# A change to a kernel

A Trainium2 kernel in raw Bass. Each change is traced through the code before it is run; then its result is given, and at the end why.

## The inputs

From the reference program:

~~~python
D_MODEL = 1024
BATCH = 1
SEQ = 256
DEPTH = 2
F32 = jnp.float32
EPS = 1e-6
NEG = -1e30
FORCE = 1e9
D_MIX = D_MODEL
D_LRU = D_MIX // 4
D_ATT = D_MIX // 2
D_CONV = D_MIX - D_LRU - D_ATT
LRU_BLOCKS = 4
LRU_BW = D_LRU // LRU_BLOCKS
LRU_CONV_W = 4
LRU_C = 8.0
HEAD_DIM = 64
N_HEADS = D_ATT // HEAD_DIM
N_KV = 2
GQA = N_HEADS // N_KV
KV_W = N_KV * HEAD_DIM
ROPE_THETA = 10000.0
CMP_LEN = 32
CMP_STRIDE = 16
CMP_HID = 256
SLC_LEN = 64
SLC_TOPN = 16
WINDOW = 512
Q_BLOCK = 128
CONV_K = 31
MOE_GROUPS = 4
MOE_EXPERTS = 4
MOE_TOPK = 2
MOE_HID = 512
IN_SIZES = [D_LRU, D_LRU, D_ATT, KV_W, KV_W, KV_W, KV_W, KV_W, KV_W, 3 * N_HEADS, 2 * D_CONV]
IN_COLS = sum(IN_SIZES)
kernel_name = 'hybrid_rglru_nsa_conformer_hmoe_adaln'
~~~

The reference program's inputs, by name, type and shape:

~~~text
x: float32 [1, 256, 1024]
c: float32 [1, 1024]
positions: int32 [1, 256]
ada_w: float32 [2, 1024, 6144]
ada_b: float32 [2, 6144]
norm1_g: float32 [2, 1024]
norm2_g: float32 [2, 1024]
w_in: float32 [2, 1024, 2328]
lru_conv_w: float32 [2, 4, 256]
lru_conv_b: float32 [2, 256]
lru_wa: float32 [2, 4, 64, 64]
lru_ba: float32 [2, 256]
lru_wx: float32 [2, 4, 64, 64]
lru_bx: float32 [2, 256]
lru_lambda: float32 [2, 256]
cmp_k_w1: float32 [2, 2048, 256]
cmp_k_w2: float32 [2, 256, 64]
cmp_v_w1: float32 [2, 2048, 256]
cmp_v_w2: float32 [2, 256, 64]
cmp_pos_k: float32 [2, 32, 64]
cmp_pos_v: float32 [2, 32, 64]
cnv_dw_w: float32 [2, 31, 256]
cnv_dw_b: float32 [2, 256]
cnv_ln_g: float32 [2, 256]
cnv_ln_b: float32 [2, 256]
out_norm_g: float32 [2, 1024]
w_out: float32 [2, 1024, 1024]
moe_rg_w: float32 [2, 1024, 4]
moe_rg_b: float32 [2, 4]
moe_re_w: float32 [2, 4, 1024, 4]
moe_re_b: float32 [2, 4, 4]
moe_w_gate: float32 [2, 4, 4, 1024, 512]
moe_w_up: float32 [2, 4, 4, 1024, 512]
moe_w_down: float32 [2, 4, 4, 512, 1024]
final_norm_g: float32 [1024]
~~~

## The kernel

This version passes the check below. Parts that the changes do not touch are left out, as marked.

~~~python
import numpy as np
import concourse.bass as bass
from concourse import mybir
from contextlib import ExitStack
P = 128
D = 1024
S = 256
TT = S // P
L = 2
KD = D // P
D_LRU, D_ATT, D_CONV = 256, 512, 256
HD, NH, NKV = 64, 8, 2
GQA = NH // NKV
CMP_LEN, CMP_STRIDE, CMP_HID = 32, 16, 256
NCMP = (S - CMP_LEN) // CMP_STRIDE + 1
LRU_W, CONV_K = 4, 31
NG, NE, FH = 4, 4, 512
EPS = 1e-6
NEG = -1e30
THETA = 10000.0
# ... lines 21 to 27 stand in the diff
def layout(fields):
# ... lines 29 to 57 left out
    put("iota", np.tile(p + 1, (P, 1)))
# ... lines 59 to 85 left out
class Waits:
    def __init__(self):
        self.n, self.turn, self.per, self.start = {}, None, {}, {}
    def __call__(self, name, by=1):
        self.n[name] = self.n.get(name, 0) + by
        return self.now(name)
    def now(self, name):
        if self.turn is None:
            return self.n[name]
        return self.turn * self.per[name] + self.n[name]
    def loop(self, turn, per):
        self.turn, self.per, self.start = turn, per, dict(self.n)
    def end(self, turns):
        for name, n in self.n.items():
            if n != self.start.get(name, 0):
# ... lines 101 to 119 stand in the diff
def place(l, name):
# ... lines 121 to 127 stand in the diff
        def sb(name, shape, dt=f32):
            return ctx.enter_context(nc.sbuf_tensor(name, shape, dt))
        def sems(names, prefix=""):
            return {n: ctx.enter_context(nc.semaphore(prefix + n)) for n in names}
# ... lines 132 to 134 left out
        x = sb("x", [P, TT, D])
        xn = sb("xn", [P, TT, D])
        hT = sb("hT", [P, KD, S])
# ... lines 138 to 144 stand in the diff
        sc = sb("sc", [P, KD])
# ... lines 146 to 154 left out
        gates = sb("gates", [P, TT, NH, 3])
# ... lines 156 to 164 stand in the diff
        mx = sb("mx", [P, NH, 4])
# ... lines 166 to 168 left out
        we = sb("we", [P, TT, NE])
        rt = sb("rt", [P, 256])
        flag = sb("flag", [1, 2], i32)
        sel = sb("sel", [P, TT, P])
        selT = sb("selT", [P, TT, P])
        wslot = sb("wslot", [P, NE])
        gcur = sb("gcur", [P, 8])
# ... lines 176 to 184 stand in the diff
        otmp = hT[:, 6:8, :].rearrange("p a b -> p (a b)")
        scmp = hT[:, 4, 0:NH * NCMP]
# ... lines 187 to 197 left out
        bank = [ctx.enter_context(nc.psum_tensor(f"bank{i}", [P, 512], f32)) for i in range(8)]
        opsum = bank[6:8]
        q = sems(SEMS + PASS_SEMS)
        second = [sems(PASS_SEMS, f"second{l}_") for l in range(L)]
        loaded = [ctx.enter_context(nc.semaphore(f"loaded{i}")) for i in range(NSLOT)]
        loaded2 = [[ctx.enter_context(nc.semaphore(f"second{l}_loaded{i}")) for i in range(3)] for l in range(L)]
        def C(name, rows=P):
            return const[:rows, CONST[name][0]:CONST[name][1]]
        def W(l, name):
            return param[l][:, PARAM[name][0]:PARAM[name][1]]
        def abank(k):
            return bank[(k - 1) % 3]
        def dbank(k):
            return bank[3 + (k - 1) % 3]
        ident, ones = C("ident"), C("ones")
# ... lines 213 to 216 left out
        def k3(ap, k):
            return ap.rearrange("p (k n) -> p k n", k=k)
# ... lines 219 to 225 stand in the diff
                return m[name], value
            return m[name], turn * TURNS[name] + (value - back * TURNS[name])
        @block.tensor
        def _(pe):
            n = Waits()
            mm = nc.tensor.matmul
# ... lines 232 to 239 left out
            def proj_tok(b, l, name, c0, width):
                w = k3(slot_of(l, name)[:, :], KD) if name != "win" else \
                    k3(slot_of(l, name)[:, 0:KD * (C_WIN[1] - C_WIN[0])], KD)
                for t in range(TT):
                    for k in range(KD):
                        last = mm(b[:, t * width:(t + 1) * width], hT[:, k, t * P:(t + 1) * P],
                                  w[:, k, c0:c0 + width], start=(k == 0), stop=(k == KD - 1))
                return last
# ... lines 248 to 265 stand in the diff
                for k in range(KD):
                    last = mm(b[:, k:k + 1], acc[:, (6 * l + part) % 3, k:D:KD], ones[:, 0:1], start=True, stop=True)
                last.then_inc(q["dve_full"], 1)
            def mod_row(part, l):
                pe.wait_ge(q["acc_ready"], n("acc_ready"))
                pe.wait_ge(q["bias_row"], n("bias_row", 16))
                for h in range(2):
                    b = act_job("row", l, part, h)
# ... lines 274 to 280 stand in the diff
                for j in range(KD // 2):
                    b = act_job("hT", l, norm, j) if j % 2 == 0 else dve_job("hT", l, norm, j)
# ... lines 283 to 286 left out
                    last.then_inc(q["act_full" if j % 2 == 0 else "dve_full"], 1)
# ... lines 288 to 293 left out
            def attention(l, t):
# ... lines 295 to 315 left out
                        nc.tensor.transpose(b[0:NH * NCMP, 0:P], scmp, ident).then_inc(q["act_full"], 1)
# ... lines 317 to 338 left out
                b = dve_job("ocmp", l, t)
# ... lines 340 to 417 stand in the diff
            mod_cols(0, 0)
            mod_cols(0, 1)
            for l in range(L):
                rows_to_hT(l, 0)
                arrived(l, "conv")
                for h in range(2):
                    last = proj_ch(act_job("conv", l, h), l, "conv", h * D_CONV, 2).then_inc(q["act_full"], 1)
# ... lines 425 to 546 left out
                last.then_inc(q["dve_full"], 1)
# ... lines 548 to 550 left out
                mm(b[:, 0:NG], C("tri"), oh[:, 0, :], start=True, stop=True)
                mm(b[:, NG:2 * NG], ones, oh[:, 0, :], start=True, stop=False)
# ... lines 553 to 573 stand in the diff
            A = nc.scalar.activation
            def step(ins):
                return ins.then_inc(q["act_steps"], 1)
            def own():
# ... lines 578 to 586 stand in the diff
            def row_roots():
# ... lines 588 to 591 left out
                A(stat[:, 2:4], stat[:, 0:2], ACT.Sqrt, bias=C("eps"), scale=1.0 / D).then_inc(q["norm_root"], 1)
            def rows_to_hT(norm):
                act.wait_ge(q["modcols"], n("modcols"))
                for j in (0, 2):
                    b = full()
                    for i in range(2):
                        k = 2 * j + i
# ... lines 599 to 632 stand in the diff
            A(sinT[:, :], arena[:, 0:S], ACT.Sin)
            A(cosT[:, :], arena[:, S:2 * S], ACT.Sin).then_inc(q["trig"], 1)
            act.wait_ge(q["lam_a"], n("lam_a"))
            A(ltmp[:, :, 2:4], ltmp[:, :, 0:2], ACT.Exp, scale=-1.0).then_inc(q["lam_e"], 1)
            act.wait_ge(q["lam_w"], n("lam_w"))
            A(ltmp[:, :, 8:10], ltmp[:, :, 4:6], ACT.Ln).then_inc(q["lam_ln"], 1)
            act.wait_ge(q["consts"], 16 * (1 + L))
# ... lines 640 to 646 stand in the diff
                b = full()
                A(cth, b[:, :], ACT.Tanh, scale=0.5).then_inc(q["act_free"], 1)
                evac(xlp[:, :, LRU_W - 1:])
                b = full()
                A(glg, b[:, :], ACT.Gelu_apprx_tanh).then_inc(q["act_free"], 1)
# ... lines 652 to 656 left out
                for i, dst in enumerate((thr, thi)):
                    b = full()
                    for ct in range(2):
                        last = A(dst[:, ct, :], b[:, ct * S:(ct + 1) * S], ACT.Tanh,
                                 bias=lamb[:, l, 2 + 2 * i + ct:3 + 2 * i + ct], scale=0.5)
# ... lines 662 to 679 left out
                A(lrs, b[:, 0:S], ACT.Sqrt, bias=C("eps"), scale=1.0 / D_LRU).then_inc(q["act_free"], 1)
# ... lines 681 to 683 left out
                for ct in range(2):
                    last = A(cacc[:, ct, :], cacc[:, ct, :], ACT.Silu, bias=W(l, "lnb")[:, ct:ct + 1],
                             scale=W(l, "lng")[:, ct:ct + 1])
# ... lines 687 to 692 stand in the diff
                      ACT.Gelu_apprx_tanh).then_inc(q["act_free"], 1)
                evac(kcmp[:, :], NKV * NCMP)
                evac(grow[:, 0:CH])
                evac(grow[:, CH:D])
                for t in range(TT):
                    w = (t + 1) * P
                    act.wait_ge(q["cmp_s"], n("cmp_s"))
                    A(scmp, scmp, ACT.Exp, scale=HD ** -0.5).then_inc(q["cmp_p"], 1)
# ... lines 701 to 715 left out
                for t in range(TT):
# ... lines 717 to 723 stand in the diff
                evac(grow[:, 0:CH])
                evac(grow[:, CH:D])
                act.wait_ge(q["lg_ready"], n("lg_ready"))
# ... lines 727 to 741 stand in the diff
            row_roots()
        @block.vector
        def _(vec):
            n = Waits()
            made = Waits()
            V = nc.vector
            def step(ins, name="dve_steps"):
                made(name)
                return ins.then_inc(q[name], 1)
            def own(name="dve_steps"):
                vec.wait_ge(q[name], made.now(name))
            def do(ins, name="dve_steps"):
                step(ins, name)
                own(name)
            def wait_drained(*key):
# ... lines 757 to 763 stand in the diff
                return V.tensor_scalar(out_, in_, s1, s2, op0, op1)
            def halves(ap):
                return ap.rearrange("p (a b) -> p a b", a=2)
            def modulation(part):
                for h in range(2):
                    name = "ada" + str(2 * part + h)
                    s, before = place(0, name)
                    vec.wait_ge(loaded[s], 16 * (before + 1))
                    w = k3(ring[s][:, :], KD)
                    dst = acc[:, part, h * CH:(h + 1) * CH]
# ... lines 774 to 832 left out
                        do(V.tensor_copy(pT[(i - 2) % 3][:, 0:2 * w], b[:, 0:2 * w]), "dve_free")
# ... lines 834 to 843 left out
                do(V.tensor_tensor(heads(oatt[t]), heads(b[:, :]), weight(0), ALU.mult), "dve_free")
# ... lines 845 to 850 left out
            gsel, own1 = rt[:, 58:60], rt[:, 158:160]
            def select_tokens():
                do(ts(gcur[:, 1:3], gsel, gcur[:, 0:1], None, ALU.is_equal))
                do(V.tensor_tensor(gcur[:, 3:5], gcur[:, 1:3], own1, ALU.mult))
# ... lines 855 to 897 stand in the diff
                for t in range(TT):
                    for h in range(2):
                        b = full()
                        dst = x[:, t, h * CH:(h + 1) * CH]
                        step(V.tensor_tensor(dst, b[:, :], dst, ALU.add), "dve_free")
                vec.wait_ge(m["dve_free"], made.now("dve_free"))
            def credits(m):
                vec.sem_inc(m["dve_free"], 3)
# ... lines 906 to 912 stand in the diff
            vec.wait_ge(q["consts"], 16 * (1 + L))
# ... lines 914 to 954 left out
            for l in range(L):
# ... lines 956 to 961 stand in the diff
                cw = W(l, "ccw").rearrange("p (a b) -> p a b", a=2)
                for j in range(CONV_K):
                    for ct in range(2):
                        if j:
                            vec.wait_ge(q["dve_steps"], made.now("dve_steps") - 1 + (j == CONV_K - 1 and ct))
# ... lines 967 to 1069 left out
                        do(V.tensor_tensor(ropa, b[:, :], grow[:, h * CH:(h + 1) * CH], ALU.mult), "dve_free")
# ... lines 1071 to 1126 left out
                do(V.memset(gcur[:, 0:1], 0.0))
                select_tokens()
# ... lines 1129 to 1134 stand in the diff
                    moe_pass(q, n, made, l, "loop")
                    n.end(NG)
                    made.end(NG)
                more = vec.value_load(flag[0:1, 0:1], min_val=0, max_val=1)
                with vec.If(more > 0):
                    m2, made2 = second[l], Waits()
                    credits(m2)
                    made2("dve_free", 3)
                    def do2(ins, name="dve_steps"):
                        ins.then_inc(m2[name], 1)
                        vec.wait_ge(m2[name], made2(name))
                    do2(V.tensor_copy(gcur[:, 0:1], rt[:, 169:170]))
                    do2(ts(own1, own1, -float(P), None, ALU.add))
                    do2(ts(gcur[:, 1:3], gsel, gcur[:, 0:1], None, ALU.is_equal))
                    do2(V.tensor_tensor(gcur[:, 3:5], gcur[:, 1:3], own1, ALU.mult))
# ... lines 1150 to 1156 stand in the diff
            do(V.reciprocal(stat[:, 4:6], stat[:, 2:4]))
# ... lines 1158 to 1161 left out
        def _(pool):
            made = Waits()
            made("acc_ready", 2)
            def do(ins, name="pool_steps"):
                ins.then_inc(q[name], 1)
                pool.wait_ge(q[name], made(name))
            def modulation(l, part, names, last_use):
                pool.wait_ge(*last_use)
                for h, (ring_l, name) in enumerate(names):
                    s, before = place(ring_l, name)
# ... lines 1172 to 1191 left out
                                   sem_at(q, written["cols", l, 3 + part]))
        @block.sync
        def _(sync):
# ... lines 1195 to 1225 left out
            first, rest = GROUP[:NSLOT], GROUP[NSLOT:]
            for l in range(L):
                head = HEADS[l]
                for i, name in enumerate(head):
                    if l == 0 and i < 2:
                        continue
                    if i >= NSLOT:
                        sync.wait_ge(*sem_at(q, used["head", l, head[i - NSLOT]]))
                    elif l:
                        sync.wait_ge(*sem_at(q, used["loop", l - 1, rest[i]], NG - 1))
                    load(l, name)
                for i, name in enumerate(first):
                    sync.wait_ge(*sem_at(q, used["head", l, head[i - NSLOT]]))
                    load_expert(l, name, 0, loaded[place(l, name)[0]])
                with sync.Fori(0, NG - 1) as g:
                    for name, last in zip(rest, first):
                        sync.wait_ge(*sem_at(q, used["loop", l, last], g))
                        load_expert(l, name, g, loaded[place(l, name)[0]])
                    for name, last in zip(first, rest):
                        sync.wait_ge(*sem_at(q, used["loop", l, last], g))
                        load_expert(l, name, g + 1, loaded[place(l, name)[0]])
                for name, last in zip(rest, first):
                    sync.wait_ge(*sem_at(q, used["loop", l, last], NG - 1))
                    load_expert(l, name, NG - 1, loaded[place(l, name)[0]])
                sync.wait_ge(q["routed"], l + 1)
                full = sync.value_load(flag[0:1, 0:1], min_val=0, max_val=1)
                with sync.If(full > 0):
                    g2 = sync.value_load(flag[0:1, 1:2], min_val=0, max_val=NG - 1)
                    for name in rest:
                        sync.wait_ge(*sem_at(q, used["loop", l, name], NG - 1))
                    for j, name in enumerate(GROUP):
                        if j >= 3:
                            sync.wait_ge(*sem_at(second[l], used["second", l, GROUP[j - 3]]))
                        load_expert(l, name, g2, loaded2[l][j % 3])
                    for name in GROUP[-3:]:
                        sync.wait_ge(*sem_at(second[l], used["second", l, name]))
            for t in range(TT):
                sync.wait_ge(q["out_ready"], t + 1)
                sync.dma_start(out[0, t * P:(t + 1) * P, :], xn[:, t, :]).then_inc(q["stored"], 16)
# ... lines 1265 to 1324 left out
~~~

## The check

Each version is built for the chip and then run in the instruction-level simulator with its race detector on. The run must end, and the outputs must be finite and agree with the reference within bounds. A version can fail by a data race, a semaphore race, a deadlock, NaN or inf, wrong values, a read of memory that it has not written, or a refusal by the build. The simulator fills memory that was never written with NaN and refuses most reads of bytes that still belong to an earlier tile. The race detector takes semaphore waits and drains, with what follows from them, as order. Queue order serves between TensorE's matmuls and transposes, except in the row-tile case below; on another engine it does not order a compute instruction's write after an earlier compute instruction's read, whatever the distance. It also counts as data races, when nothing orders them, two engines on one PSUM bank and 32-partition quadrant, reads included; two matmuls from different row tiles of one tiling mode into one bank and quadrant; and two Pool instructions in which different Q7 cores both read or both write the same 16 partitions, the cores being counted from each operand's start partition. A wait on an engine's compute instruction covers its earlier compute instructions. Most reads of SBUF or PSUM bytes last written under another tensor's name are refused, padding included.

## Change 1, to the kernel above

~~~diff
--- before.py
+++ after.py
@@ -21,7 +21,9 @@
 LP = CMP_LEN * HD // P
 CH = 512
 SLOT = 4096
-NSLOT = 6
+NSLOT = 4
+QT = SLOT // 4
+NQ = 3
 NC6 = 6 * D
 IN_COLS = 2328
 C_CONV, C_LRU, C_Q, C_KV, C_WIN = (1816, 2328), (0, 512), (512, 1024), (1024, 1536), (1536, 1816)
@@ -101,19 +103,23 @@
                 assert n - self.start.get(name, 0) == self.per[name], (name, n - self.start.get(name, 0))
                 self.n[name] += (turns - 1) * self.per[name]
         self.turn = None
-PASS_SEMS = ("act_full", "act_free", "dve_full", "dve_free", "dve_steps", "sel_ready", "hidT_read", "ys_ready")
-TURNS = {"act_full": 1 + 2 * NE, "act_free": 1 + 2 * NE, "dve_full": 4 + NE + 4, "dve_free": 4 + NE + 4,
-         "dve_steps": 2 + 4 + 1, "sel_ready": 1, "hidT_read": NE, "ys_ready": 1}
+PASS_SEMS = ("act_full", "act_free", "dve_full", "dve_free", "dve_steps", "sel_ready", "ys_ready", "hi_ready",
+             "lo_ready", "split_free", "operand_hi", "xg_ready")
+TURNS = {"act_full": 2, "act_free": NE + 2, "dve_full": 2 + NE + 1 + 4, "dve_free": 2 + NE + NE + 1 + 4,
+         "dve_steps": 6, "sel_ready": 1, "ys_ready": 1, "hi_ready": 4 * 3 * NE, "lo_ready": 4 * 3 * NE,
+         "split_free": 4 * 3 * NE, "operand_hi": NE + 1, "xg_ready": 1}
+TURNS["act_jobs"], TURNS["dve_jobs"] = TURNS["act_free"], TURNS["dve_free"]
 SEMS = ("consts", "c_in", "x_in", "sc_ready", "bias_row", "acc_ready", "acc_read", "modcols", "norm_root", "xn_ready",
         "conv_sum", "conv_sq", "conv_sd", "conv_ln", "conv_silu", "conv_sq2", "lru_conv", "lru_at", "lru_q",
         "lru_root", "lru_sq", "rope_ready", "gate_th", "cmp_s", "cmp_p", "s_ready", "p_ready", "pT_read",
         "o_free", "att_ss", "att_root", "att_n", "y_ready", "lg_ready", "lg_exp", "top_d", "top_exp",
         "routed", "lam_a", "lam_e", "lam_w", "lam_ln", "angle", "trig", "x_done", "act_steps", "gain_in",
         "out_ready", "stored", "pool_steps")
-OWN = ("ada4", "conv", "lru", "q", "kv", "ada5", "win", "cmpk", "cmpv", "ada6", "ada7", "ada8", "ada9", "ada10",
+OWN = ("conv", "lru", "q", "ada4", "kv", "win", "ada5", "ada6", "cmpk", "cmpv", "ada7", "ada8", "ada9", "ada10",
        "ada11")
 HEADS = [(("ada0", "ada1", "ada2", "ada3") if l == 0 else ()) + OWN +
          (("next0", "next1", "out0", "out1", "next2", "next3") if l < L - 1 else ("out0", "out1")) for l in range(L)]
+GATHER = ((0, 1, 2), (3, 4, 5), (6, 7))
 GROUP = ("g0", "u0", "g1", "u1", "d0", "g2", "u2", "d1", "g3", "u3", "d2", "d3")
 BEFORE = [sum(len(HEADS[i]) + NG * len(GROUP) for i in range(l)) for l in range(L)]
 TURN = len(GROUP) // NSLOT
@@ -121,7 +127,7 @@
     c = BEFORE[l] + (HEADS[l].index(name) if name in HEADS[l] else len(HEADS[l]) + GROUP.index(name))
     return c % NSLOT, c // NSLOT
 def build(nc, d, out):
-    f32, i32 = mybir.dt.float32, mybir.dt.int32
+    f32, i32, f32r = mybir.dt.float32, mybir.dt.int32, mybir.dt.float32r
     ALU, ACT, X = mybir.AluOpType, mybir.ActivationFunctionType, mybir.AxisListType.X
     ctx = ExitStack()
     with ctx:
@@ -138,7 +144,6 @@
         yT = sb("yT", [P, KD, S])
         acc = sb("acc", [P, 3, D])
         grow = sb("grow", [P, D])
-        brow = sb("brow", [1, D])
         cols = sb("cols", [P, 4, KD])
         amul = sb("amul", [P, 2, KD])
         scin = sb("scin", [P, KD])
@@ -156,9 +161,13 @@
         hidc = sb("hidc", [P, 2, 2, NKV * NCMP])
         kcmp = sb("kcmp", [P, NKV * NCMP])
         vcmp = sb("vcmp", [NCMP, NKV, HD])
-        vblk = sb("vblk", [NH * NCMP, NH, HD])
         xlp = sb("xlp", [P, 2, LRU_W - 1 + S])
         vp = sb("vp", [P, 2, CONV_K - 1 + S])
+        vblk = vp[:, :, :].rearrange("p a b -> p (a b)")[0:NH * NCMP, 0:NH * HD].rearrange("p (h e) -> p h e", h=NH)
+        wh = [sb(f"wh{i}", [P, QT], f32r) for i in range(NQ)]
+        wl = [sb(f"wl{i}", [P, QT], f32r) for i in range(NQ)]
+        xgh, xgl = (sb(name, [P, KD, P], f32r) for name in ("xgh", "xgl"))
+        hidTh, hidTl = ([sb(f"{name}{i}", [P, FH], f32r) for i in range(2)] for name in ("hidTh", "hidTl"))
         cacc = sb("cacc", [P, 2, S])
         lamb = sb("lamb", [P, L, 6])
         ltmp = sb("ltmp", [P, L, 12])
@@ -176,9 +185,9 @@
         arena = sb("arena", [P, 3072])
         silu = [arena[:, 0:512], arena[:, 512:1024]]
         hid = [arena[:, 1024:1536], arena[:, 1536:2048]]
-        hidT = [arena[:, 2048:2560], arena[:, 2560:3072]]
+        xg = arena[:, 2048:3072].rearrange("p (k c) -> p k c", c=P)
         ys = raw[:, 0:4, :].rearrange("p a b -> p (a b)")
-        xg = yT[:, 0:4, :].rearrange("p a (b c) -> p (a b) c", c=P)
+        brow = {2: xn[0:1, 1, :], 5: arena[0:1, 2 * D:3 * D]}
         sp = [arena[:, 512 * i:512 * (i + 1)] for i in range(3)]
         pT = [arena[:, 1536 + 512 * i:2048 + 512 * i] for i in range(3)]
         oatt = [hT[:, 2 * t:2 * t + 2, :].rearrange("p a b -> p (a b)") for t in range(TT)]
@@ -219,7 +228,7 @@
         def slot_of(l, name):
             return ring[place(l, name)[0]]
         block = ctx.enter_context(nc.Block())
-        written, drained, used = {}, {}, {}
+        written, drained, used, bank_of = {}, {}, {}, {}
         def sem_at(m, mark, turn=None, back=0):
             name, value = mark
             if turn is None:
@@ -248,18 +257,22 @@
             def arrived(l, name):
                 s, before = place(l, name)
                 pe.wait_ge(loaded[s], 16 * (before + 1))
-            def act_job(*key):
-                pe.wait_ge(q["act_free"], n("act_free"))
-                k = n.n["act_free"]
-                written[key], drained[key] = ("act_full", k), ("act_free", k + 3)
-                return abank(k)
-            def dve_job(*key):
-                pe.wait_ge(q["dve_free"], n("dve_free"))
-                k = n.n["dve_free"]
-                written[key], drained[key] = ("dve_full", k), ("dve_free", k + 3)
-                return dbank(k)
-            def wait_drained(*key):
-                pe.wait_ge(*sem_at(q, drained[key]))
+            def job(which, key, m, n, signalled):
+                full, free = which + "_full", which + "_free"
+                pe.wait_ge(m[free], n(free))
+                if signalled:
+                    n(full)
+                    written[key] = full, n.n[full]
+                k = n.n[free]
+                drained[key] = free, k + 3
+                bank_of[key] = abank(k) if which == "act" else dbank(k)
+                return bank_of[key]
+            def act_job(*key, m=q, n=n, signalled=True):
+                return job("act", key, m, n, signalled)
+            def dve_job(*key, m=q, n=n, signalled=True):
+                return job("dve", key, m, n, signalled)
+            def wait_drained(*key, m=q, n=n):
+                pe.wait_ge(*sem_at(m, drained[key], n.turn))
             def mod_cols(l, part):
                 b = dve_job("cols", l, part)
                 pe.wait_ge(q["acc_ready"], n("acc_ready"))
@@ -274,7 +287,7 @@
                     last = mm(b[:, :], ones, acc[:, (6 * l + part) % 3, h * CH:(h + 1) * CH], start=True, stop=False)
                     if h:
                         last.then_inc(q["acc_read"], 1)
-                    last = mm(b[:, :], C("ones", 1), brow[0:1, h * CH:(h + 1) * CH], start=False, stop=True)
+                    last = mm(b[:, :], C("ones", 1), brow[part][:, h * CH:(h + 1) * CH], start=False, stop=True)
                     last.then_inc(q["act_full"], 1)
             def rows_to_hT(l, norm):
                 pe.wait_ge(q["xn_ready"], n("xn_ready"))
@@ -340,78 +353,84 @@
                 wait_drained("pcT", l, t)
                 mm(b[:, :], pcT[0:NH * NCMP, :], vblk[:, :, :].rearrange("p a b -> p (a b)"),
                    start=True, stop=True).then_inc(q["dve_full"], 1)
-            def moe_pass(m, n, l, kind, wait_chunk):
-                def act_job(*key):
-                    pe.wait_ge(m["act_free"], n("act_free"))
-                    k = n.n["act_free"]
-                    key = (kind, l) + key
-                    written[key], drained[key] = ("act_full", k), ("act_free", k + 3)
-                    return abank(k)
-                def dve_job(*key):
-                    pe.wait_ge(m["dve_free"], n("dve_free"))
-                    k = n.n["dve_free"]
-                    key = (kind, l) + key
-                    written[key], drained[key] = ("dve_full", k), ("dve_free", k + 3)
-                    return dbank(k)
-                def wait_drained(*key):
-                    pe.wait_ge(*sem_at(m, drained[(kind, l) + key], n.turn))
+            def gather(m, n, l, kind):
                 pe.wait_ge(m["sel_ready"], n("sel_ready"))
-                b = dve_job("weights")
-                for t in range(TT):
-                    last = mm(b[:, 0:NE], sel[:, t, :], we[:, t, :], start=(t == 0), stop=(t == TT - 1))
-                last.then_inc(m["dve_full"], 1)
-                b = dve_job("selT")
-                for t in range(TT):
-                    last = nc.tensor.transpose(b[:, t * P:(t + 1) * P], sel[:, t, :], ident)
-                last.then_inc(m["dve_full"], 1)
-                for ks in ((0, 1, 2, 3), (4, 5), (6, 7)):
-                    b = act_job("gather", 0) if ks[0] == 0 else dve_job("gather", ks[0])
+                for ks in GATHER:
+                    ring_of, name = (dve_job, "dve_full") if ks is GATHER[-1] else (act_job, "act_full")
+                    b = ring_of(kind, l, "gather", ks[0], m=m, n=n)
                     for i, k in enumerate(ks):
                         for t in range(TT):
                             last = mm(b[:, i * P:(i + 1) * P], xn[:, t, k:D:KD], sel[:, t, :],
                                       start=(t == 0), stop=(t == TT - 1))
-                    last.then_inc(m["act_full" if ks[0] == 0 else "dve_full"], 1)
-                wait_drained("gather", 0)
-                wait_drained("gather", 6)
-                def up(e):
-                    for c in "gu":
-                        b = act_job("g", e) if c == "g" else dve_job("u", e)
-                        wait_chunk(c + str(e))
-                        w = k3(slot_of(l, c + str(e))[:, :], KD)
-                        for k in range(KD):
-                            last = mm(b[:, :], xg[:, k, :], w[:, k, :], start=(k == 0), stop=(k == KD - 1))
-                        last.then_inc(m["act_full" if c == "g" else "dve_full"], 1)
-                        used[kind, l, c + str(e)] = written[kind, l, c, e]
-                def down(e):
-                    b = act_job("hidT", e)
-                    wait_drained("u", e)
+                    last.then_inc(m[name], 1)
+            def moe_pass(m, n, l, kind):
+                def adrain(*key, signalled=True):
+                    return act_job(kind, l, *key, m=m, n=n, signalled=signalled)
+                def vdrain(*key, signalled=True):
+                    return dve_job(kind, l, *key, m=m, n=n, signalled=signalled)
+                def selection():
+                    b = vdrain("weights")
+                    for t in range(TT):
+                        last = mm(b[:, 0:NE], sel[:, t, :], we[:, t, :], start=(t == 0), stop=(t == TT - 1))
+                    last.then_inc(m["dve_full"], 1)
+                    b = vdrain("selT")
+                    for t in range(TT):
+                        last = nc.tensor.transpose(b[:, t * P:(t + 1) * P], sel[:, t, :], ident)
+                    last.then_inc(m["dve_full"], 1)
+                def quarter(products):
+                    i = n.n.get("hi_ready", 0) % NQ
+                    pe.wait_ge(m["hi_ready"], n("hi_ready"))
+                    for w, part in ((wh[i], 0), (wh[i], 1), (wl[i], 0)):
+                        if w is wl[i]:
+                            pe.wait_ge(m["lo_ready"], n("lo_ready"))
+                        for dst, left, c, start, stop in products:
+                            last = mm(dst, left[part], w[:, c:c + CH], start=start and w is wh[i] and part == 0,
+                                      stop=stop and w is wl[i])
+                    last.then_inc(m["split_free"], 1)
+                    n("split_free")
+                def up(c, e):
+                    b = (adrain if c == "g" else vdrain)(c, e, signalled=False)
+                    for i in range(4):
+                        quarter([(b[:, :], (xgh[:, k, :], xgl[:, k, :]), (k % 2) * CH, k == 0, k == KD - 1)
+                                 for k in (2 * i, 2 * i + 1)])
+                    written[kind, l, c, e] = ("split_free", n.n["split_free"] + NQ)
+                def transpose(e):
+                    b = vdrain("hidT", e)
+                    wait_drained(kind, l, "u", e, m=m, n=n)
                     for j in range(FH // P):
                         last = nc.tensor.transpose(b[:, j * P:(j + 1) * P], hid[e % 2][:, j:FH:FH // P], ident)
-                    last.then_inc(m["act_full"], 1)
-                    wait_drained("hidT", e)
-                    wait_chunk("d" + str(e))
-                    w = k3(slot_of(l, "d" + str(e))[:, :], FH // P)
-                    for h in range(2):
-                        for j in range(FH // P):
-                            last = mm(opsum[h][:, :], hidT[e % 2][:, j * P:(j + 1) * P], w[:, j, h * CH:(h + 1) * CH],
-                                      start=(e == 0 and j == 0), stop=(e == NE - 1 and j == FH // P - 1))
-                    last.then_inc(m["hidT_read"], 1)
-                    hidT_reads[0] += 1
-                    used[kind, l, "d" + str(e)] = ("hidT_read", hidT_reads[0])
-                hidT_reads = [n.n.get("hidT_read", 0)]
-                up(0)
-                up(1)
+                    last.then_inc(m["dve_full"], 1)
+                def down(e):
+                    wait_drained(kind, l, "hidT", e, m=m, n=n)
+                    for j in range(FH // P):
+                        left = tuple(part[e % 2][:, j * P:(j + 1) * P] for part in (hidTh, hidTl))
+                        quarter([(opsum[h][:, :], left, h * CH, e == 0 and j == 0, e == NE - 1 and j == FH // P - 1)
+                                 for h in range(2)])
+                    written[kind, l, "d", e] = ("split_free", n.n["split_free"] + NQ)
+                pe.wait_ge(m["xg_ready"], n("xg_ready"))
+                up("g", 0)
+                up("u", 0)
+                selection()
+                up("g", 1)
+                transpose(0)
+                up("u", 1)
                 down(0)
-                up(2)
+                up("g", 2)
+                transpose(1)
+                up("u", 2)
                 down(1)
-                up(3)
+                up("g", 3)
+                transpose(2)
+                up("u", 3)
                 down(2)
+                transpose(3)
+                if kind == "loop":
+                    gather(m, n, l, kind)
                 down(3)
-                n.n["hidT_read"] = hidT_reads[0]
                 pe.wait_ge(m["ys_ready"], n("ys_ready"))
                 for t in range(TT):
                     for h in range(2):
-                        b = dve_job("scatter", t, h)
+                        b = vdrain("scatter", t, h)
                         mm(b[:, :], selT[:, t, :], ys[:, h * CH:(h + 1) * CH], start=True, stop=True)\
                             .then_inc(m["dve_full"], 1)
             pe.wait_ge(q["consts"], 16 * (1 + L))
@@ -553,21 +572,17 @@
                 mm(b[:, NG:2 * NG], C("tri"), oh[:, 1, :], start=False, stop=True)
                 mm(b[:, 2 * NG:3 * NG], ones, oh[:, 0, :], start=True, stop=False)
                 mm(b[:, 2 * NG:3 * NG], ones, oh[:, 1, :], start=False, stop=True).then_inc(q["dve_full"], 1)
-                def wait_chunk(name):
-                    s, before = place(l, name)
-                    pe.wait_ge(loaded[s], n.turn * (16 * TURN) + 16 * (before + 1))
+                gather(q, n, l, "first")
                 with pe.Fori(0, NG) as g:
                     n.loop(g, TURNS)
-                    moe_pass(q, n, l, "loop", wait_chunk)
+                    moe_pass(q, n, l, "loop")
                     n.end(NG)
-                n("sel_ready")
                 pe.wait_ge(q["routed"], l + 1)
                 full = pe.value_load(flag[0:1, 0:1], min_val=0, max_val=1)
                 with pe.If(full > 0):
-                    def wait_chunk2(name):
-                        j = GROUP.index(name)
-                        pe.wait_ge(loaded2[l][j % 3], 16 * (j // 3 + 1))
-                    moe_pass(second[l], Waits(), l, "second", wait_chunk2)
+                    n2 = Waits()
+                    gather(second[l], n2, l, "second")
+                    moe_pass(second[l], n2, l, "second")
         @block.scalar
         def _(act):
             n = Waits()
@@ -578,9 +593,9 @@
                 act.wait_ge(q["act_steps"], n("act_steps"))
             def full():
                 act.wait_ge(q["act_full"], n("act_full"))
-                return abank(n.n["act_full"])
+                return abank(n("act_jobs"))
             def own_drain():
-                act.wait_ge(q["act_free"], n.n["act_full"] + 3)
+                act.wait_ge(q["act_free"], n.n["act_jobs"] + 3)
             def evac(dst, src_cols=512, rows=P):
                 b = full()
                 return A(dst, b[0:rows, 0:src_cols], ACT.Copy).then_inc(q["act_free"], 1)
@@ -599,34 +614,62 @@
                         last = A(hT[:, k, :], b[:, i * S:(i + 1) * S], ACT.Identity,
                                  bias=cols[:, 2 * norm, k:k + 1], scale=amul[:, norm, k:k + 1])
                     last.then_inc(q["act_free"], 1)
-            def moe_pass(m, n, l, kind):
-                def full():
+            def gather(m, n, l, kind, between=lambda: None):
+                for ks in GATHER[:-1]:
                     act.wait_ge(m["act_full"], n("act_full"))
-                    return abank(n.n["act_full"])
-                b = full()
-                for k in range(4):
-                    last = A(xg[:, k, :], b[:, k * P:(k + 1) * P], ACT.Identity,
-                             bias=cols[:, 2, k:k + 1], scale=amul[:, 1, k:k + 1])
-                last.then_inc(m["act_free"], 1)
+                    n("act_jobs")
+                    b = abank(n.n["act_jobs"])
+                    for i, k in enumerate(ks):
+                        last = A(xg[:, k, :], b[:, i * P:(i + 1) * P], ACT.Identity,
+                                 bias=cols[:, 2, k:k + 1], scale=amul[:, 1, k:k + 1])
+                    last.then_inc(m["act_free"], 1)
+                between()
+                act.wait_ge(*sem_at(m, drained[kind, l, "gather", 3], n.turn))
+                act.wait_ge(*sem_at(m, drained[kind, l, "gather", 6], n.turn))
+                A(xgh[:, :, :], xg, ACT.Copy).then_inc(m["operand_hi"], 1)
+            def moe_pass(m, n, l, kind, wait_chunk):
+                made = [0]
+                def split(quarters):
+                    for c in range(made[0], made[0] + quarters):
+                        name, i = GROUP[c // 4], c % 4
+                        if i == 0:
+                            wait_chunk(name)
+                        act.wait_ge(m["split_free"], n("split_free"))
+                        A(wh[c % NQ][:, :], slot_of(l, name)[:, i * QT:(i + 1) * QT], ACT.Copy)\
+                            .then_inc(m["hi_ready"], 1)
+                    made[0] += quarters
                 def gate(e):
                     if e >= 2 or kind == "loop":
                         act.wait_ge(*sem_at(m, drained[kind, l, "u", (e - 2) % NE], n.turn, int(e < 2)))
-                    b = full()
-                    A(silu[e % 2], b[:, :], ACT.Silu).then_inc(m["act_free"], 1)
+                    act.wait_ge(*sem_at(m, written[kind, l, "g", e], n.turn))
+                    n("act_jobs")
+                    A(silu[e % 2], bank_of[kind, l, "g", e][:, :], ACT.Silu).then_inc(m["act_free"], 1)
                 def hidden(e):
-                    b = full()
-                    A(hidT[e % 2], b[:, :], ACT.Copy).then_inc(m["act_free"], 1)
+                    act.wait_ge(*sem_at(m, written[kind, l, "hidT", e], n.turn))
+                    A(hidTh[e % 2][:, :], bank_of[kind, l, "hidT", e][:, :], ACT.Copy).then_inc(m["operand_hi"], 1)
+                split(7)
                 gate(0)
+                split(8)
                 gate(1)
                 hidden(0)
+                split(12)
                 gate(2)
                 hidden(1)
+                split(12)
                 gate(3)
                 hidden(2)
+                split(8)
                 hidden(3)
+                if kind == "loop":
+                    gather(m, n, l, kind, between=lambda: split(1))
+                else:
+                    split(1)
             def credits(m):
                 act.sem_inc(m["act_free"], 3)
+            def split_credits(m):
+                act.sem_inc(m["split_free"], NQ)
             credits(q)
+            split_credits(q)
             act.wait_ge(q["c_in"], 16)
             A(sc[:, :], scin[:, :], ACT.Silu).then_inc(q["sc_ready"], 1)
             act.wait_ge(q["angle"], n("angle"))
@@ -640,7 +683,6 @@
             for l in range(L):
                 if l:
                     act.wait_ge(q["x_done"], n("x_done"))
-                act.dma_start(brow[:, :], d["ada_b"][l:l + 1, 2 * D:3 * D]).then_inc(q["bias_row"], 16)
                 row_roots()
                 rows_to_hT(0)
                 evac(cu)
@@ -687,6 +729,8 @@
                 last.then_inc(q["conv_silu"], 1)
                 b = full()
                 A(crs2, b[:, 0:S], ACT.Sqrt, bias=C("eps"), scale=1.0 / D_CONV).then_inc(q["act_free"], 1)
+                act.wait_ge(q["y_ready"], 2 * l + 1)
+                act.dma_start(brow[2], d["ada_b"][l:l + 1, 2 * D:3 * D]).then_inc(q["bias_row"], 16)
                 for kv in range(2):
                     b = full()
                     A(hidc[:, kv, :, :], b[:, 0:64].rearrange("p (a b) -> p a b", a=2)[:, :, 0:NKV * NCMP],
@@ -717,7 +761,7 @@
                     act.wait_ge(q["att_ss"], n("att_ss"))
                     A(astat[:, t, 1:2], astat[:, t, 0:1], ACT.Sqrt, bias=C("eps"), scale=1.0 / D_ATT)\
                         .then_inc(q["att_root"], 1)
-                act.dma_start(brow[:, :], d["ada_b"][l:l + 1, 5 * D:6 * D]).then_inc(q["bias_row"], 16)
+                act.dma_start(brow[5], d["ada_b"][l:l + 1, 5 * D:6 * D]).then_inc(q["bias_row"], 16)
                 act.wait_ge(q["x_done"], n("x_done"))
                 row_roots()
                 rows_to_hT(1)
@@ -727,15 +771,25 @@
                 A(rt[:, 60:68], rt[:, 50:58], ACT.Exp).then_inc(q["lg_exp"], 1)
                 act.wait_ge(q["top_d"], n("top_d"))
                 A(rt[:, 142:144], rt[:, 140:142], ACT.Exp).then_inc(q["top_exp"], 1)
+                def wait_chunk(name):
+                    s, before = place(l, name)
+                    act.wait_ge(loaded[s], n.turn * (16 * TURN) + 16 * (before + 1))
+                def wait_chunk2(name):
+                    j = GROUP.index(name)
+                    act.wait_ge(loaded2[l][j % 3], 16 * (j // 3 + 1))
+                gather(q, n, l, "first")
                 with act.Fori(0, NG) as g:
                     n.loop(g, TURNS)
-                    moe_pass(q, n, l, "loop")
+                    moe_pass(q, n, l, "loop", wait_chunk)
                     n.end(NG)
                 act.wait_ge(q["routed"], l + 1)
                 more = act.value_load(flag[0:1, 0:1], min_val=0, max_val=1)
                 with act.If(more > 0):
+                    n2 = Waits()
                     credits(second[l])
-                    moe_pass(second[l], Waits(), l, "second")
+                    split_credits(second[l])
+                    gather(second[l], n2, l, "second")
+                    moe_pass(second[l], n2, l, "second", wait_chunk2)
             act.wait_ge(*sem_at(q, written["cols", L - 1, 4]))
             act.dma_start(acc[:, 1, :], d["final_norm_g"]).then_inc(q["gain_in"], 16)
             act.wait_ge(q["x_done"], n("x_done"))
@@ -757,7 +811,7 @@
                 vec.wait_ge(*sem_at(q, drained[key]))
             def full():
                 vec.wait_ge(q["dve_full"], n("dve_full"))
-                return dbank(n.n["dve_full"])
+                return dbank(n("dve_jobs"))
             def wait(name):
                 vec.wait_ge(q[name], n(name))
             def ts(out_, in_, s1, s2, op0, op1=ALU.bypass):
@@ -855,43 +909,85 @@
                 for t in range(TT):
                     do(ts(sel[:, t, :], C("iota"), gcur[:, 3 + t:4 + t], None, ALU.is_equal),
                        "sel_ready" if t == TT - 1 else "dve_steps")
-            def moe_pass(m, n, made, l, kind):
+            def maker(m, n, made):
+                def full():
+                    vec.wait_ge(m["dve_full"], n("dve_full"))
+                    n("dve_jobs")
+                    return dbank(n.n["dve_jobs"])
                 def step(ins, name="dve_steps"):
                     made(name)
                     return ins.then_inc(m[name], 1)
                 def do(ins, name="dve_steps"):
                     step(ins, name)
                     vec.wait_ge(m[name], made.now(name))
-                def full():
-                    vec.wait_ge(m["dve_full"], n("dve_full"))
-                    return dbank(n.n["dve_full"])
-                b = full()
-                step(V.tensor_copy(wslot[:, :], b[:, 0:NE]), "dve_free")
-                b = full()
-                step(V.tensor_copy(selT[:, :, :], b[:, 0:TT * P].rearrange("p (a b) -> p a b", a=2)), "dve_free")
-                for k0 in (4, 6):
-                    b = full()
-                    for i in range(2):
-                        k = k0 + i
-                        ins = ts(xg[:, k, :], b[:, i * P:(i + 1) * P], amul[:, 1, k:k + 1],
-                                 cols[:, 2, k:k + 1], ALU.mult, ALU.add)
-                        step(ins, "dve_free" if i else "dve_steps")
-                vec.wait_ge(m["dve_free"], made.now("dve_free"))
-                for e in range(NE):
+                return full, step, do
+            def gather(m, n, made, l, kind, between=lambda: None):
+                full, step, do = maker(m, n, made)
+                b = full()
+                for i, k in enumerate(GATHER[-1]):
+                    step(ts(xg[:, k, :], b[:, i * P:(i + 1) * P], amul[:, 1, k:k + 1], cols[:, 2, k:k + 1],
+                            ALU.mult, ALU.add), "dve_free" if i else "dve_steps")
+                between()
+                vec.wait_ge(m["operand_hi"], n("operand_hi"))
+                step(V.tensor_tensor(xgl[:, :, :], xg, xgh[:, :, :], ALU.subtract), "xg_ready")
+            def moe_pass(m, n, made, l, kind):
+                full, step, do = maker(m, n, made)
+                done = [0]
+                def rest(quarters):
+                    for c in range(done[0], done[0] + quarters):
+                        name, i = GROUP[c // 4], c % 4
+                        vec.wait_ge(m["hi_ready"], n("hi_ready"))
+                        step(V.tensor_tensor(wl[c % NQ][:, :], slot_of(l, name)[:, i * QT:(i + 1) * QT],
+                                             wh[c % NQ][:, :], ALU.subtract), "lo_ready")
+                        if i == 3:
+                            used[kind, l, name] = ("lo_ready", made.n["lo_ready"])
+                    done[0] += quarters
+                def hidden(e):
                     vec.wait_ge(*sem_at(m, drained[kind, l, "g", e], n.turn))
-                    b = full()
+                    vec.wait_ge(*sem_at(m, written[kind, l, "u", e], n.turn))
+                    n("dve_jobs")
+                    b = bank_of[kind, l, "u", e]
                     if e >= 2 or kind == "loop":
                         vec.wait_ge(*sem_at(m, written[kind, l, "hidT", (e - 2) % NE], n.turn, int(e < 2)))
                     step(V.scalar_tensor_tensor(hid[e % 2], b[:, :], wslot[:, e:e + 1], silu[e % 2],
                                                 ALU.mult, ALU.mult), "dve_free")
-                    if e == 1 and kind == "loop":
-                        do(ts(gcur[:, 0:1], gcur[:, 0:1], 1.0, None, ALU.add))
-                        do(ts(gcur[:, 1:3], gsel, gcur[:, 0:1], None, ALU.is_equal))
-                        do(V.tensor_tensor(gcur[:, 3:5], gcur[:, 1:3], own1, ALU.mult))
-                        for t in range(TT):
-                            step(ts(sel[:, t, :], C("iota"), gcur[:, 3 + t:4 + t], None, ALU.is_equal),
-                                 "sel_ready" if t == TT - 1 else "dve_steps")
-                vec.wait_ge(*sem_at(m, used[kind, l, "d" + str(NE - 1)], n.turn))
+                def hidden_rest(e):
+                    b = full()
+                    vec.wait_ge(m["operand_hi"], n("operand_hi"))
+                    step(V.tensor_tensor(hidTl[e % 2][:, :], b[:, :], hidTh[e % 2][:, :], ALU.subtract), "dve_free")
+                rest(11)
+                b = full()
+                step(V.tensor_copy(wslot[:, :], b[:, 0:NE]), "dve_free")
+                b = full()
+                step(V.tensor_copy(selT[:, :, :], b[:, 0:TT * P].rearrange("p (a b) -> p a b", a=2)), "dve_free")
+                vec.wait_ge(m["dve_free"], made.now("dve_free"))
+                hidden(0)
+                rest(4)
+                hidden_rest(0)
+                rest(4)
+                hidden(1)
+                if kind == "loop":
+                    do(ts(gcur[:, 0:1], gcur[:, 0:1], 1.0, None, ALU.add))
+                    do(ts(gcur[:, 1:3], gsel, gcur[:, 0:1], None, ALU.is_equal))
+                    do(V.tensor_tensor(gcur[:, 3:5], gcur[:, 1:3], own1, ALU.mult))
+                    for t in range(TT):
+                        step(ts(sel[:, t, :], C("iota"), gcur[:, 3 + t:4 + t], None, ALU.is_equal),
+                             "sel_ready" if t == TT - 1 else "dve_steps")
+                rest(8)
+                hidden_rest(1)
+                rest(4)
+                hidden(2)
+                rest(8)
+                hidden_rest(2)
+                rest(4)
+                hidden(3)
+                rest(4)
+                hidden_rest(3)
+                if kind == "loop":
+                    gather(m, n, made, l, kind, between=lambda: rest(1))
+                else:
+                    rest(1)
+                vec.wait_ge(*sem_at(m, written[kind, l, "d", NE - 1], n.turn))
                 for h in range(2):
                     step(V.tensor_tensor(ys[:, h * CH:(h + 1) * CH], opsum[h][:, :],
                                          grow[:, h * CH:(h + 1) * CH], ALU.mult), "ys_ready" if h else "dve_steps")
@@ -906,7 +1002,6 @@
             credits(q)
             made("dve_free", 3)
             step(V.memset(xlp[:, :, 0:LRU_W - 1], 0.0))
-            step(V.memset(vp[:, :, 0:CONV_K - 1], 0.0))
             wait("sc_ready")
             modulation(0)
             vec.wait_ge(q["x_in"], 32)
@@ -956,6 +1051,7 @@
                 if l:
                     normalize_rows()
                 rows_to_hT(0)
+                do(V.memset(vp[:, :, 0:CONV_K - 1], 0.0))
                 wait_drained("conv", l, 1)
                 do(ts(csq, cth, 0.5, 0.5, ALU.mult, ALU.add))
                 do(V.tensor_tensor(vp[:, :, CONV_K - 1:], cu, csq, ALU.mult))
@@ -1129,6 +1225,7 @@
                 wait_drained("row", l, 5, 1)
                 if l < L - 1:
                     gain_cols(l + 1, 0, "n1g")
+                gather(q, n, made, l, "first")
                 with vec.Fori(0, NG) as g:
                     n.loop(g, TURNS)
                     made.loop(g, TURNS)
@@ -1150,7 +1247,9 @@
                     for t in range(TT):
                         do2(ts(sel[:, t, :], C("iota"), gcur[:, 3 + t:4 + t], None, ALU.is_equal),
                             "sel_ready" if t == TT - 1 else "dve_steps")
-                    moe_pass(m2, Waits(), made2, l, "second")
+                    n2 = Waits()
+                    gather(m2, n2, made2, l, "second")
+                    moe_pass(m2, n2, made2, l, "second")
                 do(V.memset(gcur[:, 0:1], 0.0), "x_done")
             wait("norm_root")
             vec.wait_ge(q["gain_in"], 16)
~~~

### Trace

1. Diff in order.
   - Constants: `NSLOT` 6 to 4, `QT = 1024`, `NQ = 3`. `TURN = len(GROUP) // NSLOT` goes from 2 to 3.
   - `PASS_SEMS`, `TURNS`, `OWN` and `GATHER` are new or reordered.
   - `f32r` is added. `brow` moves into `xn` and `arena`, `vblk` into `vp`, `xg` into `arena`. `wh`, `wl`, `xgh`, `xgl`, `hidTh`, `hidTl` are new.
   - PE: one `job` helper, `bank_of`, `gather` ahead of the loop, weight products in quarters.
   - ScalarE: makes the high parts (`hi_ready`), and now performs the `loaded` waits. One of the two bias row loads moves.
   - VectorE: makes the low parts (`lo_ready`), marks `used`, and gathers at the end of a pass. The `vp` memset moves into the layer loop.
   - The diff has no hunk in the sync block.

2. Space. Removed: two ring slots, 2 x 16384 B, `brow` 4096 B, `vblk` 2048 B. Added: `wh` and `wl` 6 x 4096 B, `xgh` and `xgl` 2 x 4096 B, hidden parts 4 x 2048 B. Net growth is 40960 - 38912 = 2048 B per partition. The total cannot be formed because allocations are left out; growth is small.

3. Do the per-turn counts satisfy the assert in `end`?
   - ScalarE jobs: four gates plus two gather banks, 6, which is `act_free` = NE + 2. `act_full` is 2.
   - PE dve jobs: 2 + 4 `u` + 4 `hidT` + 1 gather + 4 scatter = 15, as in `TURNS`. Signalled ones are 11, matching `dve_full`.
   - ScalarE splits: 7+8+12+12+8+1 = 48. VectorE rests: 11+4+4+8+4+8+4+4+1 = 48. PE: 12 chunks x 4 = 48. All equal 4 * 3 * NE.
   - VectorE `dve_steps`: gather 1, group update 3, sel 1, ys 1, giving 6. `operand_hi` is 4 + 1.
   The assert holds.

4. Do the quarter buffers reuse safely? ScalarE writes `wh[c % 3]` after `split_free` >= c + 1, with 3 credits. Quarter 3 needs 4, meaning the PE has finished quarter 0. That PE increment follows its wait on `lo_ready`, so VectorE has read `wh[0]` and written `wl[0]`. VectorE writes `wl[0]` again only after `hi_ready` 4, which ScalarE signals after that wait. Closed by `act.wait_ge(m["split_free"], n("split_free"))`.

5. Are the new operands legal? `wh` is SBUF, written by ScalarE as f32r; `wl` is written by VectorE; both are read by the PE, which can read SBUF. `hidTl` is computed from one PSUM input and one SBUF input, within the limit of a single PSUM tensor input that the Trainium skill gives on its PSUM page. Each matmul output is 512 columns, one bank.

6. Are `hidTh` and `hidTl` written before reading? The PE waits on `drained[... "hidT", e]`, a `dve_free` increment of `hidden_rest(e)`, which waits on `operand_hi`. Both parts are there. Reuse two experts later follows the PE transpose of e+2, which comes after `down(e)` in PE order. Closed by the `written[... "hidT", e]` wait.

7. The zeros of `vblk` now live in bytes that the convolution uses. The lines that fill `vblk` are left out, so this stays undecided.

8. Now the weight loader against `NSLOT = 4`. `first, rest = GROUP[:NSLOT], GROUP[NSLOT:]` gives first = g0, u0, g1, u1 and rest = d0, g2, u2, d1, g3, u3, d2, d3. The loop has `for name, last in zip(rest, first)`. The question is whether all eight are loaded. `zip` stops at the shorter sequence: only d0, g2, u2, d1 are issued. The next loop, `zip(first, rest)`, issues g0, u0, g1, u1 of group g + 1. So each turn issues eight loads, two per slot, while the consumer adds `n.turn * (16 * TURN)` = 48, three loads per slot. g3, u3, d2, d3 are never issued inside this loop.

9. Slot numbers for layer 0. `OWN` has 15 names; the head has 4 + 15 + 6 = 25. g0 is c = 25: slot 1, before 6. u0 is slot 2, g1 slot 3, u1 slot 0. d0 is c = 29: slot 1, before 7. g3 is c = 33: slot 1, before 8.
   Loads into slot 1: heads 1, 5, 9, 13, 17, 21 make six (96), g0 makes 112, d0 makes 128.

10. Turn 0 by hand. g0 needs `loaded[1]` >= 112: met. Once `lo_ready` is 4, sync loads d0: 128, and d0 needs 128: met. When d0's low parts are done (`lo_ready` 20), sync loads g0 of group 1 into slot 1: 144. g3 of group 0 needs 16 * 9 = 144: met, with the wrong chunk. The other slots behave alike: u3 gets u0, d2 gets g1, d3 gets u1 of group 1. Turn 0 therefore ends with finite but wrong products rather than stopping.

11. Turn 1 by hand. ScalarE at g0 waits for `loaded[1]` >= 48 + 112 = 160. The semaphore stands at 144. The only next load into slot 1 is d0 for g = 1, after `sync.wait_ge(*sem_at(q, used["loop", l, last], g))` with last = g0. That mark is `lo_ready` 4, plus 48, so 52. `lo_ready` stands at 48 after turn 0. VectorE raises it only after `hi_ready` 49, and ScalarE raises that only after the 160 wait. ScalarE waits for sync, sync for VectorE, VectorE for ScalarE. The ring has no other entry: no other printed load in this phase raises `loaded[1]`.

12. Could something release it? Split credits act on `split_free`, not on `loaded`. `gather` for turn 1 was done at the end of turn 0 and does not touch the ring. The loads after the sync loop are behind the same blocked instruction. The stall stands.

13. Could a race stop the run sooner? Each early overwrite of a slot waits for `lo_ready` of the chunk it replaces, and that increment follows both the high read (through `hi_ready`) and the low read. The reused slots are thus ordered in turn 0. The `brow[5]` row at `arena` words 2048 to 3071 is read by the row matmuls; the gather writes `xg` there after `rows_to_hT(1)` and later evacuations, including `evac(grow...)` of those same row banks, so the PE read is over.

14. Weighing. The cyclic wait at the start of turn 1 of layer 0 is certain on every schedule. The wrong weights of turn 0 come earlier but show only in outputs, which the run never reaches. The left-out `vblk` filling stays a lesser uncertainty. The forecast is a hang in the first layer's expert loop.

Verdict before the run: it deadlocks (chance of passing: 3 in 100).

### Result

The version deadlocked.

~~~text
DeadlockException: Deadlock detected!
simulate(): machine quiescent with 22 timeline(s) still parked — deadlock:
  core 0 I-3849: parked on SemWait { wait: SyncWait { sync_type: semaphore, id: 187, ant_name: Some("loaded1"), wait_mode: sem_ge_reg, wait_value: None, wait_reg: Some("Activation_tmp_3845") }, receive_overhead_ns: 4 }
  core 0 I-5703: parked on SemWait { wait: SyncWait { sync_type: semaphore, id: 157, ant_name: Some("hi_ready"), wait_mode: sem_ge_reg, wait_value: None, wait_reg: Some("DVE_tmp_5700") }, receive_overhead_ns: 7 }
  core 0 I-7440: parked on SemWait { wait: SyncWait { sync_type: semaphore, id: 186, ant_name: Some("loaded0"), wait_mode: sem_ge_imm, wait_value: Some(320), wait_reg: None }, receive_overhead_ns: 35 }
  core 0 I-8001: parked on SemWait { wait: SyncWait { sync_type: semaphore, id: 158, ant_name: Some("lo_ready"), wait_mode: sem_ge_reg, wait_value: None, wait_reg: Some("SP_tmp_7583") }, receive_overhead_ns: 0 }
  core 0 I-802: parked on SemWait { wait: SyncWait { sync_type: semaphore, id: 157, ant_name: Some("hi_ready"), wait_mode: sem_ge_reg, wait_value: None, wait_reg: Some("PE_tmp_799") }, receive_overhead_ns: 29 }
[cut]
~~~

## Trying a fix

Steps 8 to 11 found it: `loaded1`, `hi_ready` and `lo_ready` are that cycle. Every `zip` needs the chunk `NSLOT` places earlier; the next layer's `rest[i]` slips alike. Separately, VectorE signals `xg_ready` five times per layer, but the PE counts four: layer 1 starts one short.

~~~diff
--- before.py
+++ after.py
@@ -578,4 +578,5 @@
                     moe_pass(q, n, l, "loop")
                     n.end(NG)
+                n("xg_ready")
                 pe.wait_ge(q["routed"], l + 1)
                 full = pe.value_load(flag[0:1, 0:1], min_val=0, max_val=1)
@@ -1332,5 +1333,5 @@
                         sync.wait_ge(*sem_at(q, used["head", l, head[i - NSLOT]]))
                     elif l:
-                        sync.wait_ge(*sem_at(q, used["loop", l - 1, rest[i]], NG - 1))
+                        sync.wait_ge(*sem_at(q, used["loop", l - 1, GROUP[i - NSLOT]], NG - 1))
                     load(l, name)
                 for i, name in enumerate(first):
@@ -1338,11 +1339,11 @@
                     load_expert(l, name, 0, loaded[place(l, name)[0]])
                 with sync.Fori(0, NG - 1) as g:
-                    for name, last in zip(rest, first):
+                    for name, last in zip(rest, GROUP):
                         sync.wait_ge(*sem_at(q, used["loop", l, last], g))
                         load_expert(l, name, g, loaded[place(l, name)[0]])
-                    for name, last in zip(first, rest):
+                    for name, last in zip(first, GROUP[-NSLOT:]):
                         sync.wait_ge(*sem_at(q, used["loop", l, last], g))
                         load_expert(l, name, g + 1, loaded[place(l, name)[0]])
-                for name, last in zip(rest, first):
+                for name, last in zip(rest, GROUP):
                     sync.wait_ge(*sem_at(q, used["loop", l, last], NG - 1))
                     load_expert(l, name, NG - 1, loaded[place(l, name)[0]])
~~~

Each turn now issues twelve loads, three per slot, each after the low parts of the chunk it replaces, so 160 on `loaded1` is reached. The layer 1 wait on `xg_ready` becomes 6 and orders the PE read of `xgl` after its write. No space is added. The hang hid later turns, the second pass and layer 1, and the left-out filling of `vblk` inside `vp` stays the largest risk. Chance of passing: 77 in 100.

The patched version gave wrong values.

~~~text
output 0 (1, 256, 1024): relative error 1.417e+00 (under 2e-2 is asked for); farthest at (0, 187, 256): 27.978750228881836 for -11.782808303833008
~~~

### A second try, on top of the first

The run now ends, so the deadlock is gone; a fault that it hid shows: wrong values, relative error 1.417. In `moe_pass` the PE takes VectorE banks in the order `u0`, `weights`, `selT`, then `hidT`. VectorE's `full()` names the bank by counting `dve_jobs` in the order that it drains: `weights`, `selT`, `u0`. So `wslot` is copied from the bank of `up("u", 0)`, and `selT` from the bank of the weights, while the semaphore counts still agree. `drained` for `u0` likewise names the first release, which is that of `wslot`. The change's order `up("u", 0)` before `selection()` set it off. This repair gives both engines one order. `hidden(0)` needs `wslot`, so for one order the PE's `selection()` has to move ahead. The later jobs match already.

~~~diff
--- before.py
+++ after.py
@@ -410,6 +410,6 @@
                 pe.wait_ge(m["xg_ready"], n("xg_ready"))
                 up("g", 0)
+                selection()
                 up("u", 0)
-                selection()
                 up("g", 1)
                 transpose(0)
~~~

Jobs 1 to 4 of a pass become `weights`, `selT`, `u0`, `hidT` on both engines, in the loop and in the second pass, and the drain mark of `u0` again names its own release. All totals per turn stay the same. The three banks are free by then, so the move adds no wait in a circle. The left-out filling of `vblk` and the new places of `brow` remain the risk of wrong values. Chance of passing: 82 in 100.

The patched version passed the check.

The second run shows the deadlock gone, and the last, which differs only in where `selection()` stands, shows that this order caused the wrong values. The patched version was not run on a chip. The `rest[i]` and `xg_ready` hunks were not tested alone. The patch cures both faults shown and keeps the split operands and four slots. It gives up having `up("u", 0)` ahead of the two selection jobs. `selection()` before `up("g", 0)` would also match the bank orders.

## Why change 1 failed

The deciding rule is in the code: a wait needs loads that are issued. At six slots both halves of `GROUP` had six names, so each `zip` was complete. A chip would hang too; the Trainium skill's "Debugging Trainium Hangs" lists unsatisfiable semaphore waits.

The second rule is that banks named by counting need one job order on both engines. Formerly the weights and `selT` came before every `up`.

The trace in hindsight. The forecast was right, and steps 8 to 11 decided it; their numbers recount.

Three faults were missed. Step 3 compared totals and not job order, and the second run showed the mismatched banks as wrong values. The missing `xg_ready` count was found by reading; no run shows it, since the first patch already mended it. The same holds for `rest[i]` in the layer 1 head loads: it names `d0`, `g2`, `u2` and `d1`, while the chunks being replaced are `g3`, `u3`, `d2` and `d3`. Steps 8 to 13 looked only at layer 0.

The turn 0 wrong weights of step 10 are gone from the patched version. Step 7 rested on left-out lines; the patched version keeps `vblk` in `vp` and passes, so the aliasing did no harm in this check.

To carry over. When a ring's slot count changes, recount the loads issued per slot per turn in unedited producer loops, especially a `zip` of two slices whose lengths were equal only at the old count. Compare job order between engines as well as totals.
